# A change to a kernel

A Trainium2 kernel in Tile. Each change is traced through the code before it is run; then its result is given, and at the end why.

## The inputs

From the reference program:

~~~python
D_MODEL = 2048
BATCH = 1
SEQ = 256
DEPTH = 1
N_META = 16
CONV_W = D_MODEL // 2
N_CONV_GROUPS = 16
CONV_K = 3
RWKV_W = D_MODEL // 2
HEAD_N = 64
N_RWKV_HEADS = RWKV_W // HEAD_N
DECAY_LORA = 96
AAA_LORA = 96
GATE_LORA = 256
D_FF = 5632
FFN_K = 3
RMS_EPS = 1e-6
GN_EPS = 64e-5
DECAY_SCALE = math.exp(-0.5)
CONV_COLS = 3 * CONV_W
RWKV_COLS = 3 * RWKV_W + DECAY_LORA + AAA_LORA + GATE_LORA
IN_COLS = CONV_COLS + RWKV_COLS
N_MIXERS = 4
HEAD_DIM = 64
N_HEADS = D_MODEL // HEAD_DIM
N_KV_HEADS = N_HEADS // 4
GQA_GROUP = N_HEADS // N_KV_HEADS
WINDOW = 128
Q_BLOCK = 128
DIFF_HEADS = D_MODEL // (2 * HEAD_DIM)
DIFF_V_DIM = 2 * HEAD_DIM
HGRN_HEAD_DIM = 128
HGRN_HEADS = D_MODEL // HGRN_HEAD_DIM
HGRN_CHUNK = 64
IDX_HEADS = 16
IDX_DIM = 64
TOPK_MAX = 256
CONV_WIDTH = 3
NUM_BUCKETS = 32
MAX_DISTANCE = 128
N_SWA = len(range(0, DEPTH, N_MIXERS))
N_DIFF = len(range(1, DEPTH, N_MIXERS))
N_HGRN = len(range(2, DEPTH, N_MIXERS))
SWA_IN = sum(SWA_SPLITS)
def setup_inputs(seed=0):
    out = dict(first_inputs(seed))
    for name, value in second_inputs(seed + 1).items():
        if name != "x":
            out[name + "_2"] = value
    return out
def setup_inputs(seed=0):
    import zlib
    import numpy as np
    out = dict(_drawn_inputs(seed))
    spreads = {}
    factors = {'w_decay_up': 8.0, 'k_k': 7.489, 'ln_x_b': 3.223, 'swa_sinks_2': 5.346}
    for name, (base, spread) in spreads.items():
        noise = np.random.default_rng([zlib.crc32(name.encode()), seed]).standard_normal(out[name].shape)
        drawn = base * np.exp(spread * noise) if base else spread * noise
        out[name] = __import__('jax').numpy.asarray(drawn.astype(out[name].dtype))
    for name, factor in factors.items():
        out[name] = (out[name] * factor).astype(out[name].dtype)
    return out
~~~

## The kernel

This version passes the check below. Parts that the changes do not touch are left out, as marked.

~~~python
import math
from contextlib import ExitStack
import numpy as np
import concourse.bass as bass
import concourse.tile as tile
from concourse import mybir
from concourse._compat import with_exitstack
F32 = mybir.dt.float32
F32R = mybir.dt.float32r
AF = mybir.ActivationFunctionType
ALU = mybir.AluOpType
AX = mybir.AxisListType
PSUM = bass.MemoryType.PSUM
DRAM = bass.MemoryType.DRAM
P = 128
D = 2048
KB = D // P
SEQ = 256
META = 16
T = SEQ + META
T0 = 14
NT = T - T0
TC = T - 12
DFF = 5632
FB = DFF // P
CW = 1024
RW = 1024
RMS_EPS = 1e-6
GN_EPS = 64e-5
DECAY = math.exp(-0.5)
CH = 64
NCK = 5
NH = 32
LN_SHIFT = 16
PARTS = [(0, 12), (12, 12), (24, 12), (36, 8)]
UK = 2
TABLE_TANH = "exp_and_others"
TABLE_LN = "natural_log_exp_and_others"
TABLE_SILU = "silu_and_others"
class Meter:
    def __init__(self, eng, fixed, per):
        self._eng, self._fixed, self._per = eng, fixed, per
        self.spent = 0.0
    def __getattr__(self, name):
        f = getattr(self._eng, name)
        def call(o, *args, **kw):
            n = 1
            for s in o.shape[1:]:
                n *= s
            per = self._per * (6.0 if name == "reciprocal" else 1.0)
            if name != "dma_start":
                self.spent += self._fixed + per * n
            return f(o, *args, **kw)
        return call
class Weights:
    def __init__(self, nc, act, dve, pools, plan, nraw, nring, dk):
# ... lines 57 to 61 left out
        for w, col, ncols, k0, nk in plan:
            self.starts.append(len(self.units))
            for d in range(0, nk, dk):
                n = min(dk, nk - d)
                self.loads.append((w, col, ncols, k0 + d, n))
                for k in range(0, n, UK):
                    self.units.append((len(self.loads) - 1, k, k0 + d + k, min(UK, n - k), ncols))
        self.starts.append(len(self.units))
        self.raw, self.hi, self.lo = {}, {}, {}
        self.n_load = 0
        self.n_split = 0
    def load_to(self, j):
        while self.n_load < min(len(self.loads), j):
            w, col, ncols, k0, nk = self.loads[self.n_load]
            t = self.raw_pool.tile([P, nk * ncols], F32, tag="raw", name="raw")
            v = t.rearrange("p (k c) -> p k c", c=ncols)
            self.nc.sync.dma_start(v, w[k0 * P:(k0 + nk) * P, col:col + ncols].rearrange("(k p) c -> p k c", p=P))
            self.raw[self.n_load] = t
            self.n_load += 1
    def ensure(self, u):
        last = min(u, len(self.units) - 1)
        while self.n_split <= last:
# ... lines 84 to 87 left out
            hi = self.hi_pool.tile([P, nk * ncols], F32R, tag="hi", name="hi")
            lo = self.lo_pool.tile([P, nk * ncols], F32R, tag="lo", name="lo")
# ... lines 90 to 96 left out
def kernel_body(ctx, tc, a, out, dbg=None):
# ... lines 98 to 101 left out
    def dump(name, ap):
        if name in dbg:
            nc.sync.dma_start(dbg[name], ap)
    V = Meter(nc.vector, 0.07, 1.04e-3)
    A = Meter(nc.scalar, 0.10, 0.84e-3)
    G = Meter(nc.gpsimd, 0.19, 2.0e-3)
    PEM = Meter(nc.tensor, 0.01, 1.67e-3)
# ... lines 109 to 114 left out
    s_in = a["swa_w_in_2"][0]
    s_out = a["swa_w_out_2"][0]
    f_up = a["ffn_w_up_2"][0]
    f_dn = a["ffn_w_down_2"][0]
    stop = dbg.get("stop", 99)
    RC = 3 * CW
    def plan_cols(w, cols, k0=0, nk=KB, ncols=256):
        return [(w, c, ncols, k0, nk) for c in cols]
    order = [("R", 0), ("R", 1), ("C", 0), ("C", 1), ("R", 2), ("R", 3), ("C", 2), ("C", 3)]
    plan1 = [(w_in, RC + 3072, 192, 0, KB), (w_in, RC + 3264, 256, 0, KB)]
    for kind, jj in order:
        if kind == "R":
            plan1 += plan_cols(w_in, [RC + s * RW + jj * 256 for s in (1, 0, 2)])
        else:
            plan1 += plan_cols(w_in, [s * CW + jj * 256 for s in (1, 2, 0)])
    for half in range(2):
        plan1 += plan_cols(w_out, range(0, D, 256), half * 8, 8)
    def plan_ffn(wu, wd):
        pl = []
        for pi, (b0, nb) in enumerate(PARTS):
            for c in range(nb // 2):
                pl += plan_cols(wu, [b0 * P + c * 256, DFF + b0 * P + c * 256])
                if pi > 0 and c == 0:
                    pl += plan_cols(wd, range(0, D, 256), *PARTS[pi - 1])
        b0, nb = PARTS[-1]
        pl += plan_cols(wd, (0, 256), b0, nb - 2)
        pl += plan_cols(wd, (0, 256), b0 + nb - 2, 2)
        pl += plan_cols(wd, range(512, D, 256), b0, nb)
        return pl
    plan2 = plan_ffn(w_gu, w_dn)
    plan2 += plan_cols(s_in, (2048, 2304, 2560, 2816)) + plan_cols(s_in, range(0, D, 256))
    plan2 += plan_cols(s_out, (0, 256), 0, 14) + plan_cols(s_out, (0, 256), 14, 2)
    plan2 += plan_cols(s_out, range(512, D, 256))
    plan2 += plan_ffn(f_up, f_dn)
    right = ExitStack()
    def pool(stack, name, bufs, side=None, **kw):
        return stack.enter_context(tc.tile_pool(name=name, bufs=bufs, side=side, reuse_waits="tile", **kw))
    w1s = ExitStack()
    w1p = [pool(w1s, n, b, side="right") for n, b in (("raw1", 3), ("hi1", 6), ("lo1", 6))]
    mixs = ExitStack()
    mixp = pool(mixs, "mixp", 1, side="right")
    cst = pool(ctx, "cst", 1)
    xs = pool(ctx, "xs", 1)
    hpool = pool(ctx, "hpool", 1)
    dram = ctx.enter_context(tc.tile_pool(name="dscr", bufs=1, space=DRAM))
    acc_ps = ctx.enter_context(tc.tile_pool(name="accps", bufs=4, space=PSUM))
    bg_ps = ctx.enter_context(tc.tile_pool(name="bgps", bufs=4, space=PSUM))
    cur = {"W": Weights(nc, A, V, w1p, plan1, 3, 6, 4), "e": 0, "table": None}
    bg = []
    credit = [0.0, 0.0]
    def step(g):
        try:
            next(g)
        except StopIteration:
            bg.remove(g)
    def step_bg(unit_time):
        pe0 = PEM.spent
        credit[0] = min(2.0, credit[0] + unit_time)
        credit[1] = min(2.0, credit[1] + unit_time)
        for g in list(bg):
# ... lines 175 to 182 left out
            credit[1] -= A.spent - a0 - dp
    held = set()
    def hold(name):
        while name in held:
            yield
        held.add(name)
    def drain(*gs):
        while any(g in bg for g in gs):
            for g in list(bg) if held else gs:
                if g in bg:
                    step(g)
    def bps(name="bg"):
        return bg_ps.tile([P, 512], F32, tag="bg", name=name)
    evicts = []
    def evict(g):
        bg.insert(0, g)
        evicts.append(g)
    def gemm(widths, rhs_h, rhs_l, N, ps=None, start=True, stop=True, stagger=False):
        W, e = cur["W"], cur["e"]
        cur["e"] += 1
        u0, u1 = W.starts[e], W.starts[e + 1]
        k0 = W.units[u0][2]
        kl = W.units[u1 - 1][2] + W.units[u1 - 1][3] - 1
        if ps is None:
            while len(evicts) > 1:
                drain(evicts.pop(0))
            ps = [acc_ps.tile([P, 512], F32, tag="acc", name="acc") for _ in widths]
        cbs = []
        c0 = 0
        for m, pt in zip(widths, ps):
            cbs.append((c0, m, pt))
            c0 += m
        def run(u, some):
            _, _, uk0, unk, _ = W.units[u]
            for k in range(unk):
                kb = uk0 + k
                st = start and kb == k0
                sp = stop and kb == kl
                for c0, m, pt in some:
                    o = pt[:m, :N]
                    hi, lo = W.hi[u][:, k, c0:c0 + m], W.lo[u][:, k, c0:c0 + m]
                    nc.tensor.matmul(o, hi, rhs_h(kb), start=st, stop=False)
                    nc.tensor.matmul(o, hi, rhs_l(kb), start=False, stop=False)
                    nc.tensor.matmul(o, lo, rhs_h(kb), start=False, stop=sp)
            v0, a0 = V.spent, A.spent
            W.ensure(u + W.ahead + 1)
            t = unk * 3 * (N / 2400.0 + 0.0025) * len(some)
            credit[0] -= V.spent - v0
            credit[1] -= A.spent - a0
            step_bg(t)
        if stagger:
            W.ensure(u1 - 1)
            for cb in cbs:
                for u in range(u0, u1):
                    run(u, [cb])
        else:
            for u in range(u0, u1):
                W.ensure(u)
                run(u, cbs)
        for u in range(u0, u1):
            del W.hi[u], W.lo[u]
        return ps
    def need(name):
        if cur["table"] != name:
            nc.scalar.preload_act_table_set(name)
            cur["table"] = name
    def tanh(o, i, **kw):
        need(TABLE_TANH)
        A.activation(o, i, AF.Tanh, **kw)
    def ln_exp(o, i, scale, bias=None):
        need(TABLE_LN)
        A.activation(o, i, AF.Ln, scale=scale)
        if bias is None:
            A.activation(o, o, AF.Exp, scale=-0.5)
        else:
            A.activation(o, o, AF.Exp, scale=-0.5, bias=bias)
    def newton(y, x, half, t):
        A.activation(t, y, AF.Square)
        V.scalar_tensor_tensor(t, x, -half, t, op0=ALU.mult, op1=ALU.mult)
        V.scalar_tensor_tensor(y, t, 1.5, y, op0=ALU.add, op1=ALU.mult)
    def rsqrt_mean(r, ps, t):
        ln_exp(r, ps, 1.0 / D)
        newton(r, ps, 0.5 / D, t)
    def split_x(hi, lo, src):
        A.activation(hi, src, AF.Copy)
        V.tensor_tensor(lo, src, hi.bitcast(F32), op=ALU.subtract)
    ph0s = ExitStack()
    ph0 = pool(ph0s, "ph0", 1)
    cc = cst.tile([P, 384], F32, name="cc")
# ... lines 272 to 275 left out
    xt = [ph0.tile([P, D], F32, name=f"xt{g}") for g in range(2)]
    mt = ph0.tile([META, D], F32, name="mt")
    gr = ph0.tile([KB, P], F32, name="gr")
# ... lines 279 to 285 left out
    ones = cst.tile([P, P], F32, name="ones")
    V.memset(ones, 1.0)
    cvals = cst.tile([P, 4], F32, name="cvals")
# ... lines 289 to 291 left out
    pcol = cst.tile([P, 640], F32, name="pcol")
# ... lines 293 to 295 left out
    def param(name, src, nrows, width=P):
        pidx[name] = n_rows[0]
        off = 0
        while off < nrows:
            t, r = divmod(n_rows[0], P)
            n = min(P - r, nrows - off)
            row_loads.append((t, r, n, width, src, off))
            off += n
            n_rows[0] += n
# ... lines 305 to 319 left out
    def pc(name, i=0, rows=P):
        j = pidx[name] + i
        return pcol[:rows, j:j + 1]
    prow = [ph0.tile([P, P], F32, name=f"prow{t}") for t in range(ptiles)]
    for t in range(ptiles):
# ... lines 325 to 328 left out
    gcol = cst.tile([P, KB], F32, name="gcol")
# ... lines 330 to 332 left out
    xh = xs.tile([P, KB, T], F32R, tag="xh", name="xh")
    xl = xs.tile([P, KB, T], F32R, tag="xl", name="xl")
    h_dram = dram.tile([P, KB, T], F32, name="h_dram")
    hst = ph0.tile([P, KB, T], F32, name="hst")
    def load_x(k):
        pt = bps()
        transpose(pt[:, 0:META], mt[:, k * P:(k + 1) * P], ident[:META, :META])
        for g in range(2):
            transpose(pt[:, META + g * P:META + (g + 1) * P], xt[g][:, k * P:(k + 1) * P], ident)
        gk = gcol[:, k:k + 1]
        A.activation(xh[:, k, :], pt[:, :T], AF.Copy, scale=gk)
        V.scalar_tensor_tensor(xl[:, k, :], pt[:, :T], gk, xh[:, k, :].bitcast(F32), op0=ALU.mult, op1=ALU.subtract)
        if k % 2:
            V.tensor_copy(hst[:, k, :], pt[:, :T])
        else:
            A.activation(hst[:, k, :], pt[:, :T], AF.Copy)
    tb = ph0.tile([33, NH], F32, name="tb")
    ohm = ph0.tile([33, 384], F32, name="ohm")
# ... lines 351 to 353 left out
    dB = dram.tile([NH, 384], F32, name="dB")
# ... lines 355 to 359 left out
    rsb = hpool.tile([P, T], F32, tag="rs", name="rs_in")
    mu1 = cst.tile([P, 28], F32, name="mu1")
    wa_h = cst.tile([P, 16], F32, name="wa_h")
    ka_h = cst.tile([P, 16], F32, name="ka_h")
    def first_gen():
# ... lines 365 to 369 left out
        sst = ph0.tile([P, 3], F32, name="sst")
        junk = ph0.tile([P, D], F32, name="junk")
# ... lines 372 to 375 left out
        for i, (n, off) in enumerate(((META, 0), (P, META), (P, META + P))):
            dg = ph0.tile([P, P], F32, name=f"dg{i}")
# ... lines 378 to 394 left out
        ext = ph0.tile([32, 384], F32, name="ext")
        V.tensor_copy(ext, pe[0:32, 0:384])
        nc.gpsimd.dma_start(dB, ext)
    def mul(name, i=0, rows=P):
        j = pidx[name] + i
        return pcol[:rows, j:j + 1], mu1[:rows, j - pidx["mu_wd"]:j - pidx["mu_wd"] + 1]
    xa = lambda k: xh[:, k, :]
    xb = lambda k: xl[:, k, :]
    xac = lambda k: xh[:, k, 12:T]
    xbc = lambda k: xl[:, k, 12:T]
    fg = first_gen()
    bg.append(fg)
    credit[0] = credit[1] = 1e9
    pz = gemm([96, 96], xa, xb, T)
    drain(fg)
    credit[0] = credit[1] = 0.0
    ph0s.close()
    mixc = mixp.tile([P, 8, NT], F32, tag="m0", name="mixc")
    mixr = mixp.tile([P, 8, NT], F32, tag="m1", name="mixr")
# ... lines 414 to 417 left out
    zs = [rp1.tile([P, T + 1], F32, name=f"z{i}") for i in range(4)]
    for z in zs:
        V.memset(z[:, 0:1], 0.0)
    WL = 17 + 4 * 65
    escan = rp1.tile([P, WL], F32, name="escan")
    wst = [rp1.tile([P, WL], F32, name=f"wst{i}") for i in range(2)]
# ... lines 424 to 427 left out
    ARs = [rp1.tile([P, 2, NCK, 2, CH], F32, name=f"AR{i}") for i in range(2)]
    BKs = [rp1.tile([P, 2, NCK, 2, CH], F32, name=f"BK{i}") for i in range(2)]
    Vs = [rp1.tile([P, 2, NCK * CH], F32, name=f"V{i}") for i in range(2)]
# ... lines 431 to 434 left out
    rs2 = rp1.tile([P, TC], F32, name="rs2c")
    V.tensor_tensor(rs2, rsb[:, 12:], rsb[:, 12:], op=ALU.mult)
    wdt = rp1.tile([96, T], F32, name="wdt")
    adt = rp1.tile([96, T], F32, name="adt")
    sgt = rp1.tile([P, 2, T], F32, name="sgt")
    def meta_main(t):
        return t[:, 0:META], t[:, META:T].rearrange("p (c s) -> p c s", s=CH)
    def slots(t, prev):
        o = 0 if prev else 1
        return t[:, o:o + META], t[:, 17:].rearrange("p (c s) -> p c s", s=65)[:, :, o:o + CH]
    def shift(z, mu, mu_1, dst, rows=P):
        t1 = tmp.tile([P, T], F32, tag="t1", name="t1")
        A.activation(t1[:rows], z[:rows, 1:T + 1], AF.Copy, scale=mu_1)
        V.scalar_tensor_tensor(dst, z[:rows, 0:T], mu, t1[:rows], op0=ALU.mult, op1=ALU.add)
    def wa_gen(pz):
        for i in range(2):
            V.tensor_tensor(zs[i][:96, 1:], pz[i][:96, :T], rsb[:96], op=ALU.mult)
        yield
        m, m1 = mul("mu_wd", 0, 96)
        shift(zs[0], m, m1, wdt, 96)
        tanh(wdt, wdt)
        yield
        m, m1 = mul("mu_ad", 0, 96)
        shift(zs[1], m, m1, adt, 96)
        yield
    def gd_gen(pz):
        for i in range(2):
            V.tensor_tensor(zs[2 + i][:, 1:], pz[i][:, :T], rsb, op=ALU.mult)
        yield
        for i in range(2):
            m, m1 = mul("mu_gd", i)
            t2 = tmp.tile([P, T], F32, tag="k", name="t2")
            shift(zs[2 + i], m, m1, t2)
            tanh(t2, t2, scale=0.5)
            V.tensor_scalar(sgt[:, i, :], t2, 0.5, 0.5, op0=ALU.mult, op1=ALU.add)
            yield
    def co(h):
        return (h % 2) * P + (h // 2) * 64
    def rwkv(jj, ev):
        sl = jj % 2
        AR, BK, Vt = ARs[sl], BKs[sl], Vs[sl]
        wdu = rp2.tile([96, 256], F32, name="wdu")
        aau = rp2.tile([96, 256], F32, name="aau")
        gup = rp2.tile([P, 2, 256], F32, name="gup")
# ... lines 479 to 482 left out
        PC = rp2.tile([P, 2, NCK], F32, name="PC")
        bv = rp2.tile([P, 2, NT], F32, name="bv")
        Pm = [tmp.tile([P, WL], F32, tag="Pm", name="Pm") for _ in range(2)]
# ... lines 486 to 488 left out
        for p in range(2):
# ... lines 490 to 494 left out
            th[p] = tmp.tile([P, T], F32, tag="tw", name="th")
            ta[p] = tmp.tile([P, T], F32, tag="ta", name="ta")
# ... lines 497 to 500 left out
        for p in range(2):
            rec = tmp.tile([P, T], F32, tag="sq", name="rec")
            up = tmp.tile([P, T], F32, tag="t1", name="up")
            dn = tmp.tile([P, T], F32, tag="k", name="dn")
# ... lines 505 to 511 left out
            Pi[p] = tmp.tile([P, WL], F32, tag="Pi", name="Pi")
# ... lines 513 to 529 left out
        for p in range(2):
            j = 2 * jj + p
            kt = tmp.tile([P, T], F32, tag="k", name="kt")
# ... lines 533 to 535 left out
            sq = tmp.tile([P, T], F32, tag="sq", name="sq")
# ... lines 537 to 540 left out
            ssk = tmp.tile([P, T], F32, tag="sq", name="ssk")
            rn = tmp.tile([P, T], F32, tag="rn", name="rn")
            rt2 = tmp.tile([P, T], F32, tag="rt2", name="rt2", bufs=1)
            V.tensor_scalar(ssk, pn[:, :T], 1e-24, None, op0=ALU.max)
            ln_exp(rn, ssk, float(2.0 ** LN_SHIFT), c_ln)
            fac = tmp.tile([P, T], F32, tag="t1", name="fac")
            V.tensor_scalar(fac, ta[p], ka_h[:, j:j + 1], ka_h[:, 8 + j:9 + j], op0=ALU.mult, op1=ALU.add)
            k2[p] = tmp.tile([P, T], F32, tag="k2", name="k2")
# ... lines 549 to 552 left out
            kkn = tmp.tile([P, T], F32, tag="tw", name="kkn")
            V.scalar_tensor_tensor(kkn, kt, pc("k_k", j), rn, op0=ALU.mult, op1=ALU.mult)
            av = tmp.tile([P, T], F32, tag="t1", name="av")
            A.activation(av, ta[p], AF.Copy, scale=0.5, bias=0.5)
            b = tmp.tile([P, T], F32, tag="sq", name="b")
# ... lines 558 to 574 left out
        for p in range(2):
            j = 2 * jj + p
            rt = tmp.tile([P, T], F32, tag="k", name="rt")
# ... lines 578 to 583 left out
            rk = tmp.tile([P, T], F32, tag="sq", name="rk")
# ... lines 585 to 589 left out
            yield
        held.remove("tmp")
        ev["r_done"] = True
        def vgen():
            for p in range(2):
                while "tmp" in held:
                    yield
                j = 2 * jj + p
                m, m1 = mul("mu", 16 + j)
                shift(ev["v"][p], m, m1, Vt[:, p, 48:])
                V.tensor_tensor(bv[:, p, :], bv[:, p, :], Vt[:, p, 48 + T0:], op=ALU.mult)
                yield
        ev["vgen"] = vgen
        AS = rp2.tile([P, NCK, 4, P], F32, name="AS")
        for cs in ((0, 1), (2, 3), (4,)):
            pg = [bps(), bps()]
            for ci, c in enumerate(cs):
                for p in range(2):
                    for hh in range(2):
                        q = (2 * ci + p) * P
                        mm(pg[hh][:, q:q + P], BK[64 * hh:64 * hh + 64, p, c].rearrange("p s t -> p (s t)"),
                           AR[64 * hh:64 * hh + 64, p, c].rearrange("p s t -> p (s t)"), start=True, stop=True)
            nn = len(cs)
            for hh in range(2):
                V.tensor_tensor(AS[:, cs[0]:cs[0] + nn, 2 * hh:2 * hh + 2, :],
                                pg[hh][:, :2 * nn * P].rearrange("p (c h s) -> p c h s", s=P, h=2),
                                gmask[:, None, None, :].to_broadcast([P, nn, 2, P]), op=ALU.mult)
                yield
        yield from hold("inv")
        dA = dram.tile([36, 32, 32], F32, tag="dA", name="dA", bufs=2)
        dX = dram.tile([36, 32, 32], F32, tag="dX", name="dX", bufs=2)
# ... lines 621 to 624 left out
        AU = rp1.tile([36, 32, 32], F32, tag="AU", name="AU")
        X = rp1.tile([36, 32, 32], F32, tag="X", name="X")
# ... lines 627 to 631 left out
        for i in range(31):
            n, m = i + 1, 31 - i
            px = rp1.tile([36, 272], F32, tag="px", name="px")
# ... lines 635 to 644 left out
        TG = rp1.tile([64, 512], F32, name="TG")
# ... lines 646 to 659 left out
        A.activation(AS[0:32, 1:5, :, 32:64].rearrange("i c h t -> i (c h) t"),
                     p21[0:32].rearrange("i (u t) -> i u t", t=32), AF.Copy)
        held.remove("inv")
        yield
        S = None
        Yt = rp2.tile([P, 2, NT], F32, name="Yt")
        def tok(c):
            pt = bps()
            for p in range(2):
                transpose(pt[:, p * P:(p + 1) * P], BK[:, p, c].rearrange("p s t -> p (s t)"), ident)
                mm(pt[64:128, 256 + p * P:256 + (p + 1) * P], Vt[:, p, c * CH:(c + 1) * CH], ident,
                   start=True, stop=True)
            bt = rp2.tile([P, 256], F32, name="bt")
            uv = rp2.tile([P, 256], F32, name="uv")
            A.activation(bt, pt[:, 0:256], AF.Copy)
            A.activation(uv[64:128], pt[64:128, 256:512], AF.Copy)
            V.memset(uv[0:64], 0.0)
            return bt, uv
        nxt = tok(0)
        yield
        for c in range(NCK):
# ... lines 681 to 691 left out
            ws = rp2.tile([64, 2, 128], F32, name="ws")
# ... lines 693 to 704 left out
            if c + 1 < NCK:
# ... lines 706 to 709 left out
                Sn = rp2.tile([P, 2, 64], F32, name="S")
                pv = pS[:, 0:128].rearrange("p (a v) -> p a v", v=64)
                dec = PC[:, :, c:c + 1].to_broadcast([P, 2, 64])
                if S is None:
                    V.tensor_tensor(Sn, pv, dec, op=ALU.mult)
                else:
                    V.tensor_tensor(Sn, pv, S, op=ALU.add)
                    V.tensor_tensor(Sn, Sn, dec, op=ALU.mult)
            tt = 62 if c == 0 else 0
            n = CH - tt
            pY = bps()
# ... lines 721 to 725 left out
            for h in range(4):
                p, hh = h % 2, h // 2
                mm(pY[64 * hh:64 * hh + 64, p * 64:p * 64 + n], uv[:, co(h):co(h) + 64],
                   AS[:, c, h, 64 + tt:128], start=S is None, stop=S is None or p == 1)
            yo = 0 if c == 0 else 2 + (c - 1) * CH
            A.activation(Yt[:, :, yo:yo + n], pY[:, 0:128].rearrange("p (a t) -> p a t", t=64)[:, :, 0:n], AF.Copy)
            if c + 1 < NCK:
                S = Sn
            yield
        yield from hold("tmp")
        for p in range(2):
            j = 2 * jj + p
            pm = bps()
            mm(pm[:, :NT], bones, Yt[:, p, :], start=True, stop=True)
            yc = tmp.tile([P, NT], F32, tag="k", name="yc")
            V.scalar_tensor_tensor(yc, pm[:, :NT], -1.0 / 64, Yt[:, p, :], op0=ALU.mult, op1=ALU.add)
            sq = tmp.tile([P, NT], F32, tag="sq", name="sq2")
# ... lines 743 to 746 left out
            xe = tmp.tile([P, NT], F32, tag="sq", name="xe")
            rs = tmp.tile([P, NT], F32, tag="rn", name="rs2")
            rt2 = tmp.tile([P, NT], F32, tag="rt2", name="rt3", bufs=1)
            V.tensor_scalar(xe, pv[:, :NT], 1.0 / 64, GN_EPS, op0=ALU.mult, op1=ALU.add)
            ln_exp(rs, xe, 1.0)
            yield
            newton(rs, xe, 0.5, rt2)
            V.tensor_tensor(yc, yc, rs, op=ALU.mult)
            yield
            pgt = bps()
# ... lines 757 to 761 left out
            if p:
                held.remove("tmp")
            yield
    def conv_c(zc, pcg):
        for i in range(2):
            V.tensor_tensor(zc[i], pcg[i][:, :TC], rs2, op=ALU.mult)
        yield
    def conv_h(zc, phx, jj):
# ... lines 770 to 772 left out
        for i in range(2):
            j = 2 * jj + i
            t1 = tmp.tile([P, TC], F32, tag="t1c", name="t1c", bufs=1)
# ... lines 776 to 782 left out
    def conv_b(zc, pgb, jj):
        for i in range(2):
            V.tensor_tensor(mixc[:, 2 * jj + i, :], pgb[i][:, 2:TC], zc[i][:, :NT], op=ALU.mult)
        yield
    evict(wa_gen(pz))
    pz = gemm([P, P], xa, xb, T)
    evict(gd_gen(pz))
    rw, evs = {}, {}
    def zev(zz, pz, ev, nm):
        for i in range(2):
            V.tensor_tensor(zz[i][:, 1:], pz[i][:, :T], rsb, op=ALU.mult)
        ev[nm] = zz
        yield
    def z_free(ev, nm, g):
        while ev is not None and nm not in ev and g in bg:
            for o in list(bg) if held else [g]:
                if o in bg:
                    step(o)
    prev = (None, None)
    for kind, jj in order:
        if kind == "R":
            if jj >= 2:
                drain(rw[jj - 2])
            ev = {}
            if jj:
                z_free(evs[jj - 1], "r_done", rw[jj - 1])
            evs[jj] = ev
            rw[jj] = rwkv(jj, ev)
            bg.append(rw[jj])
            for s, nm in enumerate(("k", "r", "v")):
                pz = gemm([P, P], xa, xb, T)
                slot = (s + jj) % 2
                zz = [zs[2 * slot], zs[2 * slot + 1]]
                if nm == "r" and prev[0] is not None:
                    z_free(prev[0], "v_done", prev[1])
                if nm == "v":
                    z_free(ev, "k_done", rw[jj])
                evict(zev(zz, pz, ev, nm))
                if nm == "v":
                    def vg(ev=ev, g=rw[jj]):
                        while "vgen" not in ev or "v" not in ev:
                            yield
                        yield from ev["vgen"]()
                        ev["v_done"] = True
                    vgi = vg()
                    bg.append(vgi)
                    prev = (ev, vgi)
        else:
            zc = [tmp.tile([P, TC], F32, tag="zc", name="zc") for _ in range(2)]
# ... lines 832 to 834 left out
            for g in evicts:
                drain(g)
    cvs = xs.tile([P, 2, 8, NT], F32R, tag="xh", name="cvs")
    hpart = xs.tile([P, KB, NT], F32, tag="xl", name="hpart")
    for k in range(8):
        split_x(cvs[:, 0, k, :], cvs[:, 1, k, :], mixc[:, k, :])
    def ev_part(c, pm):
        for i in range(2):
            if i:
                A.activation(hpart[:, 2 * c + i, :], pm[i][:, :NT], AF.Copy)
            else:
                V.tensor_copy(hpart[:, 2 * c + i, :], pm[i][:, :NT])
        yield
    for c in range(8):
        pm = gemm([P, P], lambda k: cvs[:, 0, k, :], lambda k: cvs[:, 1, k, :], NT)
        evict(ev_part(c, pm))
    drain(*evicts)
    drain(*[rw[jj] for jj in range(4)])
    dump("mixc", mixc)
    dump("mixr", mixr)
# ... lines 855 to 858 left out
    hacc = hpool2.tile([P, KB, NT], F32, tag="hacc", name="hacc")
    sst_ = {}
    def ss_tile(name, n):
        t = hpool2.tile([P, T], F32, tag=name, name=name)
        G.memset(t[:, :n], RMS_EPS * D / P)
        return t[:, :n]
    W2 = Weights(nc, A, V, w2p, plan2, 3, 12, 8)
    rwh = mixp.tile([P, 8, NT], F32R, tag="m0", name="rwh")
    rwl = xs.tile([P, 8, NT], F32R, tag="xh", name="rwl")
# ... lines 868 to 870 left out
    def rstd(sss, n, name):
        pr = bps()
        for i, s in enumerate(sss):
            mm(pr[:, :n], ones, s, start=i == 0, stop=i == len(sss) - 1)
        r = hpool2.tile([P, T], F32, tag=name, name=name)
        t = hpool2.tile([P, T], F32, tag="rtmp", name="rtmp")
        rsqrt_mean(r[:, :n], pr[:, :n], t[:, :n])
        return r[:, :n]
    def square(tp, src, n):
        sq = tp.tile([P, n], F32, tag="sqn", name="sqn", bufs=3)
        A.activation(sq, src, AF.Square)
        return sq
    def ev_sum(acc, k0, pm, n, tp, add, ss, tail):
        for i in range(2):
            k = k0 + i
            if add is None:
                V.tensor_copy(acc[:, k, :], pm[i][:, :n])
            else:
                V.tensor_tensor(acc[:, k, :], add[:, k, :], pm[i][:, :n], op=ALU.add)
            if ss is not None:
                sq = square(tp, acc[:, k, :], n)
                if tail is not None:
                    tail.append(sq)
                else:
                    G.tensor_tensor(ss, ss, sq, op=ALU.add)
            yield
    def resid(acc, sss, hsrc, n, gpost, gpre, tp):
        r = rstd(sss, n, "rpost")
        nh = xs.tile([P, KB, n], F32R, tag="xh", name="nh")
        nl = xs.tile([P, KB, n], F32R, tag="xl", name="nl")
        ss2 = ss_tile("ss2", n)
        sqs = []
        for k in range(KB):
            m1 = tp.tile([P, n], F32, tag="m1", name="m1", bufs=3)
            eng = G if k % 3 else V
            eng.tensor_tensor(m1, acc[:, k, :], r, op=ALU.mult)
            V.scalar_tensor_tensor(acc[:, k, :], m1, pc(*gpost(k)), hsrc(k), op0=ALU.mult, op1=ALU.add)
# ... lines 908 to 911 left out
        def sums():
            for k in range(KB):
                sq = square(tp, acc[:, k, :], n)
                (V if k % 2 else G).tensor_tensor(ss2, ss2, sq, op=ALU.add)
                if k % 2:
                    yield
        g = sums()
        bg.append(g)
        return nh, nl, ss2, g
    def ffn(fp, tp, nh, nl, rs_of, n, N, conv, both, accd):
        nha = lambda k: nh[:, k, :]
        nla = lambda k: nl[:, k, :]
        nhu = lambda k: nh[:, k, n - N:]
        nlu = lambda k: nl[:, k, n - N:]
        fh, fl = {}, {}
        rs = []
        if both:
            zpad = [fp.tile([P, N + 2], F32, name=f"zpad{i}") for i in range(4)]
            for z in zpad:
                V.memset(z[:, 0:2], 0.0)
        def conv3(pz, cidx, slot, dst):
            if both:
                z = zpad[slot]
                V.tensor_tensor(z[:, 2:], pz[:, :N], rs[0], op=ALU.mult)
            else:
                z = tp.tile([P, N + 2], F32, tag="zg", name="zg")
                V.tensor_tensor(z, pz[:, :N + 2], rs[0], op=ALU.mult)
            t = tp.tile([P, N], F32, tag=f"cv{slot // 2}", name="cv", bufs=3)
            A.activation(t, z[:, 2:], AF.Copy, scale=pc(*cidx(2)))
            yield
            V.scalar_tensor_tensor(t, z[:, 1:N + 1], pc(*cidx(1)), t, op0=ALU.mult, op1=ALU.add)
            V.scalar_tensor_tensor(t, z[:, 0:N], pc(*cidx(0)), t, op0=ALU.mult, op1=ALU.add)
            dst.append(t)
        def ev_gate(pg, b, gt):
            if not rs:
                rs.append(rs_of())
            for i in range(2):
                yield from conv3(pg[i], (lambda tap, b=b + i: conv(0, tap, b)), i, gt)
                need(TABLE_SILU)
                A.activation(gt[i], gt[i], AF.Silu)
                yield
        def ev_up(pu, b, gt):
            for i in range(2):
                if both:
                    o = []
                    yield from conv3(pu[i], (lambda tap, b=b + i: conv(1, tap, b)), 2 + i, o)
                    ut = o[0]
                else:
                    ut = tp.tile([P, N], F32, tag="cv1", name="ut", bufs=3)
                    V.tensor_tensor(ut, pu[i][:, :N], rs[0][:, n - N:], op=ALU.mult)
                V.tensor_tensor(ut, ut, gt[i], op=ALU.mult)
                yield
                fh[b + i] = fp.tile([P, N], F32R, tag="fh", name="fh", bufs=14)
                fl[b + i] = fp.tile([P, N], F32R, tag="fl", name="fl", bufs=14)
                split_x(fh[b + i], fl[b + i], ut)
                yield
        fha = lambda k: fh[k]
        fla = lambda k: fl[k]
        ss = ss_tile("ssd", N)
        tail = []
        up_ev = None
        for pi, (b0, nb) in enumerate(PARTS):
            for c in range(nb // 2):
                b = b0 + 2 * c
                gt = []
                evict(ev_gate(gemm([P, P], nha, nla, n), b, gt))
                up_ev = ev_up(gemm([P, P], nhu, nlu, N), b, gt)
                evict(up_ev)
                if pi > 0 and c == 0:
                    for o in range(8):
                        pd = gemm([P, P], fha, fla, N)
                        evict(ev_sum(accd, 2 * o, pd, N, tp, accd if pi > 1 else None, None, None))
        pd0 = gemm([P, P], fha, fla, N, stop=False)
        pd1 = gemm([P, P], fha, fla, N, stop=False)
        drain(up_ev)
        gemm([P, P], fha, fla, N, ps=pd0, start=False)
        evict(ev_sum(accd, 0, pd0, N, tp, accd, ss, None))
        gemm([P, P], fha, fla, N, ps=pd1, start=False)
        evict(ev_sum(accd, 2, pd1, N, tp, accd, ss, None))
        for o in range(2, 8):
            pd = gemm([P, P], fha, fla, N, stagger=o == 7)
            evict(ev_sum(accd, 2 * o, pd, N, tp, accd, ss, tail if o == 7 else None))
        drain(*evicts)
        evicts.clear()
        return [ss] + tail
    N2 = SEQ
    with ExitStack() as st:
        tp = pool(st, "wo", 2)
        ssa = ss_tile("ssa", NT)
        tail = []
        for c in range(8):
            pm = gemm([P, P], lambda k: rwh[:, k - 8, :], lambda k: rwl[:, k - 8, :], NT, stagger=c == 7)
            evict(ev_sum(hacc, 2 * c, pm, NT, tp, hpart, ssa, tail if c == 7 else None))
        drain(*evicts)
        evicts.clear()
        cur["W"], cur["e"] = W2, 0
# ... lines 1008 to 1010 left out
    with ExitStack() as st:
        fp = pool(st, "f1", 1)
        tp = pool(st, "f1t", 2)
        dump("hacc", hacc)
        if stop <= 1:
            return
        hin = [None] * KB
        for k in range(4):
            hin[k] = tp.tile([P, NT], F32, tag="hin", name="hin", bufs=6)
            nc.scalar.dma_start(hin[k], h_dram[:, k, T0:])
        def hsrc(k):
            if k + 4 < KB:
                hin[k + 4] = tp.tile([P, NT], F32, tag="hin", name="hin", bufs=6)
                nc.scalar.dma_start(hin[k + 4], h_dram[:, k + 4, T0:])
            return hin[k]
        W2.ensure(7)
        nh, nl, ss2, sg = resid(hacc, [ssa] + tail, hsrc, NT, lambda k: ("g_post_mix", k),
                                lambda k: ("g_pre_ffn", k), tp)
        def rs_of():
            drain(sg)
            return rstd([ss2], NT, "rpre")
        accd = hp3.tile([P, KB, N2], F32, tag="accd", name="accd")
        ssd = ffn(fp, tp, nh, nl, rs_of, NT, N2, lambda w, tap, b: ("conv_ffn", tap * FB + b), False, accd)
        h1 = hacc[:, :, NT - N2:]
        W2.ensure(W2.starts[cur["e"]] + 7)
        nh, nl, ss2, sg = resid(accd, ssd, lambda k: h1[:, k, :], N2, lambda k: ("g_post_ffn", k),
                                lambda k: ("norm_g", k), tp)
        drain(sg)
    with ExitStack() as st:
        ap = pool(st, "at", 1)
        tp = pool(st, "att", 2)
        nha = lambda k: nh[:, k, :]
        nla = lambda k: nl[:, k, :]
        sink = ap.tile([P, NH], F32, name="sink")
        sk = a["swa_sinks_2"]
        nc.gpsimd.dma_start(sink, bass.AP(tensor=sk.tensor, offset=sk.offset, ap=[[0, P], [1, NH]]))
        biases = {}
        def load_bias(i):
            t = tp.tile([P, 4, 256], F32, tag="bias", name="bias", bufs=2)
            nc.gpsimd.dma_start(t, bass.AP(tensor=dB.tensor, offset=dB.offset + 4 * i * 384,
                                           ap=[[1, P], [384, 4], [1, 256]]))
            biases[i] = t
        kT = ap.tile([P, 8, N2], F32, name="kT")
        vT = ap.tile([P, 4, N2], F32, name="vT")
        vt = ap.tile([P, 2, 512], F32, name="vt")
        of = hpool2.tile([P, KB, N2], F32, tag="hacc", name="of")
        rq = ap.tile([P, N2], F32, name="rq")
        rs = []
        def ev_k(c, pk):
            if not rs:
                rs.append(rstd([ss2], N2, "rpre"))
                V.tensor_scalar(rq, rs[0], 0.125, None, op0=ALU.mult)
            for i in range(2):
                b = 2 * c + i
                for hh in range(2):
                    V.tensor_tensor(kT[64 * hh:64 * hh + 64, 2 * b + hh, :], pk[i][64 * hh:64 * hh + 64, :N2],
                                    rs[0][64 * hh:64 * hh + 64], op=ALU.mult)
                yield
            if c == 1:
# ... lines 1070 to 1073 left out
        def ev_v(c, pv):
            for i in range(2):
                V.tensor_tensor(vT[:, 2 * c + i, :], pv[i][:, :N2], rs[0], op=ALU.mult)
                yield
            if c == 1:
                for g in range(2):
                    pt = bps()
                    for b in range(4):
                        transpose(pt[:, b * P:(b + 1) * P], vT[:, b, g * P:(g + 1) * P], ident)
                    A.activation(vt[:, g, :], pt, AF.Copy)
                    yield
# ... lines 1085 to 1088 left out
        def attn(i, pq):
            r2 = "p (b t) -> p b t"
            qT = tp.tile([P, 2, N2], F32, tag="qT", name="qT")
# ... lines 1092 to 1096 left out
            sb = tp.tile([P, 4, 384], F32, tag="sb", name="sb")
            mx = tp.tile([P, 2, 4], F32, tag="mx", name="mx")
            for x, (q0, nk, dst, boff) in enumerate(((128, 256, 0, 0), (0, 128, 256, 128))):
                pS = [bps(), bps()]
                for pr in range(2):
# ... lines 1102 to 1104 left out
                for hh in range(2):
                    V.tensor_tensor(sb[:, hh:4:2, dst:dst + nk],
                                    pS[hh][:, :2 * nk].rearrange("p (h k) -> p h k", k=nk),
                                    bias[:, hh:4:2, boff:256], op=ALU.add)
                yield
                V.tensor_reduce(mx[:, x, :], sb[:, :, dst:dst + nk], axis=AX.X, op=ALU.max)
                yield
            if i + 2 < 8:
# ... lines 1113 to 1115 left out
            nm = tp.tile([P, 2, 4], F32, tag="nm", name="nm")
            V.tensor_scalar(nm, mx, -1.0, None, op0=ALU.mult)
            es = tp.tile([P, 2, 4], F32, tag="es", name="es")
            V.tensor_tensor(es, skb, mx, op=ALU.subtract)
            den = tp.tile([P, 2, 4], F32, tag="den", name="den")
            need(TABLE_LN)
            A.activation(es, es, AF.Exp)
            yield
            for h in range(4):
                A.activation(sb[:, h, 0:256], sb[:, h, 0:256], AF.Exp, bias=nm[:, 0, h:h + 1],
                             accum_out=den[:, 0, h:h + 1])
                A.activation(sb[:, h, 256:384], sb[:, h, 256:384], AF.Exp, bias=nm[:, 1, h:h + 1],
                             accum_out=den[:, 1, h:h + 1])
                if h % 2:
                    yield
            V.tensor_tensor(den, den, es, op=ALU.add)
            V.reciprocal(den, den)
            for h in range(4):
                V.tensor_scalar(sb[:, h, 0:256], sb[:, h, 0:256], den[:, 0, h:h + 1], None, op0=ALU.mult)
                V.tensor_scalar(sb[:, h, 256:384], sb[:, h, 256:384], den[:, 1, h:h + 1], None, op0=ALU.mult)
                if h == 1:
                    yield
            yield
            PT = tp.tile([P, 4, 384], F32, tag="PT", name="PT", bufs=1)
            for kb in range(3):
                pt = bps()
                for h in range(4):
                    transpose(pt[:, h * P:(h + 1) * P], sb[:, h, kb * P:(kb + 1) * P], ident)
                src = pt.rearrange("p (h q) -> p h q", q=P)
                dst = PT[:, :, (256, 0, 128)[kb]:(256, 0, 128)[kb] + P]
                if kb == 1:
                    V.tensor_copy(dst, src)
                else:
                    A.activation(dst, src, AF.Copy)
                yield
            pO = bps()
            for h in range(4):
                pr, hh = divmod(h, 2)
                o = pO[64 * hh:64 * hh + 64, pr * 256:(pr + 1) * 256]
                mm(o[:, 0:128], vt[:, 0, i * 64:(i + 1) * 64], PT[:, h, 128:256], start=True, stop=True)
                mm(o[:, 128:256], vt[:, 0, i * 64:(i + 1) * 64], PT[:, h, 256:384], start=True, stop=False)
                mm(o[:, 128:256], vt[:, 1, i * 64:(i + 1) * 64], PT[:, h, 0:128], start=False, stop=True)
            V.tensor_copy(of[:, 2 * i:2 * i + 2, :].rearrange("p b (q t) -> p (b q) t", t=P)[:, :, ::-1],
                          pO.rearrange("p (b t) -> p b t", t=P))
            yield
        ags = []
        for i in range(8):
            pq = gemm([P, P], nha, nla, N2)
            g = attn(i, pq)
            ags.append(g)
            evict(g)
            if i >= 1:
                drain(ags[i - 1])
        oh = xs.tile([P, KB, N2], F32R, tag="xh", name="oh")
        ol = xs.tile([P, KB, N2], F32R, tag="xl", name="ol")
        for k in range(14):
            split_x(oh[:, k, :], ol[:, k, :], of[:, k, :])
        oha = lambda k: oh[:, k, :]
        ola = lambda k: ol[:, k, :]
        evicts.clear()
        pm0 = gemm([P, P], oha, ola, N2, stop=False)
        pm1 = gemm([P, P], oha, ola, N2, stop=False)
        drain(*ags)
        for k in range(14, 16):
            split_x(oh[:, k, :], ol[:, k, :], of[:, k, :])
        dump("of", of)
        acc2 = hpool2.tile([P, KB, N2], F32, tag="hacc", name="acc2")
        ss = ss_tile("ssa", N2)
        tail = []
        gemm([P, P], oha, ola, N2, ps=pm0, start=False)
        evict(ev_sum(acc2, 0, pm0, N2, tp, None, ss, None))
        gemm([P, P], oha, ola, N2, ps=pm1, start=False)
        evict(ev_sum(acc2, 2, pm1, N2, tp, None, ss, None))
        for c in range(2, 8):
            pm = gemm([P, P], oha, ola, N2, stagger=c == 7)
            evict(ev_sum(acc2, 2 * c, pm, N2, tp, None, ss, tail if c == 7 else None))
        drain(*evicts)
        evicts.clear()
        W2.ensure(W2.starts[cur["e"]] + 7)
        nh, nl, ss2, sg = resid(acc2, [ss] + tail, lambda k: accd[:, k, :], N2, lambda k: ("norm_g", 16 + k),
                                lambda k: ("norm_g", 32 + k), tp)
        drain(sg)
    h2 = acc2
    dump("h2", h2)
    accf = hp3.tile([P, KB, N2], F32, tag="accd", name="accf")
    with ExitStack() as st:
        fp = pool(st, "f2", 1)
        tp = pool(st, "f2t", 2)
        ssf = ffn(fp, tp, nh, nl, lambda: rstd([ss2], N2, "rpre"), N2, N2,
                  lambda w, tap, b: ("ffn_conv", tap * 2 * FB + w * FB + b), True, accf)
        r = rstd(ssf, N2, "rpost")
        for q in range(4):
            for k in range(4 * q, 4 * q + 4):
                m1 = tp.tile([P, N2], F32, tag="m1", name="m1", bufs=3)
                (G if k % 3 else V).tensor_tensor(m1, accf[:, k, :], r, op=ALU.mult)
                V.scalar_tensor_tensor(accf[:, k, :], m1, pc("norm_g", 48 + k), h2[:, k, :], op0=ALU.mult, op1=ALU.add)
            for g in range(2):
# ... lines 1213 to 1215 left out
                ot = tp.tile([P, 512], F32, tag="ot", name="oto", bufs=4)
                A.activation(ot, pt, AF.Copy)
                nc.sync.dma_start(out[0, g * P:(g + 1) * P, q * 512:(q + 1) * 512], ot)
def constants():
# ... lines 1220 to 1235 left out
    hot[32, ~ok] = 1.0
    return {"c_mat": cm, "c_hot": hot}
_INS = ["x", "meta_tokens", "g_pre_mix", "w_in", "conv_w", "mu_rwkv", "w_decay_up", "w0", "a_up", "a0", "g_up",
        "k_k", "k_a", "r_k", "ln_x_w", "ln_x_b", "w_out", "g_post_mix", "g_pre_ffn", "w_gate_up", "conv_ffn",
        "w_down", "g_post_ffn", "rel_bias_table_2", "norm_g_2", "ffn_w_up_2", "ffn_conv_2", "ffn_w_down_2",
        "swa_w_in_2", "swa_w_out_2", "swa_sinks_2"]
def kernel(**inputs):
    import concourse.bacc as bacc
    from concourse.bass_utils import run_bass_kernel_spmd
    nc = bacc.Bacc("TRN2", target_bir_lowering=False, num_devices=1)
    arrays, aps = {}, {}
    src = {name: np.ascontiguousarray(inputs[name]) for name in _INS}
    src.update(constants())
    for name, arr in src.items():
        arrays[f"in_{name}_dram"] = arr
        aps[name] = nc.dram_tensor(f"in_{name}_dram", arr.shape, mybir.dt.from_np(arr.dtype),
                                   kind="ExternalInput").ap()
    out = nc.dram_tensor("out_0_dram", (1, SEQ, D), F32, kind="ExternalOutput").ap()
    with tile.TileContext(nc) as tc:
        kernel_body(tc, aps, out)
    r = run_bass_kernel_spmd(nc, [arrays], core_ids=[0])
    return r.results[0]["out_0_dram"]
~~~

## The check

Each version is built for the chip and then run in the instruction-level simulator with its race detector on. The run must end, and the outputs must be finite and agree with the reference within bounds. A version can fail by a data race, a semaphore race, a deadlock, NaN or inf, wrong values, a read of memory that it has not written, or a refusal by the build. The simulator fills memory that was never written with NaN and refuses most reads of bytes that still belong to an earlier tile. Tile gives a tile its slot at its first write; tiles of one tag take their slots in the order in which the code first writes them, while other ready work may be reordered; a deadlock over slots is found when the kernel is built. The race detector takes semaphore waits and drains, with what follows from them, as order. Queue order serves between TensorE's matmuls and transposes, except in the row-tile case below; on another engine it does not order a compute instruction's write after an earlier compute instruction's read, whatever the distance. It also counts as data races, when nothing orders them, two engines on one PSUM bank and 32-partition quadrant, reads included; two matmuls from different row tiles of one tiling mode into one bank and quadrant; and two Pool instructions in which different Q7 cores both read or both write the same 16 partitions, the cores being counted from each operand's start partition. A wait on an engine's compute instruction covers its earlier compute instructions. Most reads of SBUF or PSUM bytes last written under another tensor's name are refused, padding included.

## Change 1, to the kernel above

~~~diff
--- before.py
+++ after.py
@@ -929,14 +929,15 @@
             zpad = [fp.tile([P, N + 2], F32, name=f"zpad{i}") for i in range(4)]
             for z in zpad:
                 V.memset(z[:, 0:2], 0.0)
-        def conv3(pz, cidx, slot, dst):
+        def scaled(pz, slot):
             if both:
-                z = zpad[slot]
-                V.tensor_tensor(z[:, 2:], pz[:, :N], rs[0], op=ALU.mult)
-            else:
-                z = tp.tile([P, N + 2], F32, tag="zg", name="zg")
-                V.tensor_tensor(z, pz[:, :N + 2], rs[0], op=ALU.mult)
-            t = tp.tile([P, N], F32, tag=f"cv{slot // 2}", name="cv", bufs=3)
+                V.tensor_tensor(zpad[slot][:, 2:], pz[:, :N], rs[0], op=ALU.mult)
+                return zpad[slot]
+            z = tp.tile([P, N + 2], F32, tag="zg", name="zg")
+            V.tensor_tensor(z, pz[:, :N + 2], rs[0], op=ALU.mult)
+            return z
+        def conv3(z, cidx, tag, dst):
+            t = tp.tile([P, N], F32, tag=tag, name="cv", bufs=3)
             A.activation(t, z[:, 2:], AF.Copy, scale=pc(*cidx(2)))
             yield
             V.scalar_tensor_tensor(t, z[:, 1:N + 1], pc(*cidx(1)), t, op0=ALU.mult, op1=ALU.add)
@@ -945,20 +946,26 @@
         def ev_gate(pg, b, gt):
             if not rs:
                 rs.append(rs_of())
+            zz = [scaled(pg[i], i) for i in range(2)]
+            yield
             for i in range(2):
-                yield from conv3(pg[i], (lambda tap, b=b + i: conv(0, tap, b)), i, gt)
+                yield from conv3(zz[i], (lambda tap, b=b + i: conv(0, tap, b)), "cv0", gt)
                 need(TABLE_SILU)
                 A.activation(gt[i], gt[i], AF.Silu)
                 yield
         def ev_up(pu, b, gt):
+            us = []
+            if both:
+                zz = [scaled(pu[i], 2 + i) for i in range(2)]
+            else:
+                for i in range(2):
+                    us.append(tp.tile([P, N], F32, tag="cv1", name="ut", bufs=3))
+                    V.tensor_tensor(us[i], pu[i][:, :N], rs[0][:, n - N:], op=ALU.mult)
+            yield
             for i in range(2):
                 if both:
-                    o = []
-                    yield from conv3(pu[i], (lambda tap, b=b + i: conv(1, tap, b)), 2 + i, o)
-                    ut = o[0]
-                else:
-                    ut = tp.tile([P, N], F32, tag="cv1", name="ut", bufs=3)
-                    V.tensor_tensor(ut, pu[i][:, :N], rs[0][:, n - N:], op=ALU.mult)
+                    yield from conv3(zz[i], (lambda tap, b=b + i: conv(1, tap, b)), "cv1", us)
+                ut = us[i]
                 V.tensor_tensor(ut, ut, gt[i], op=ALU.mult)
                 yield
                 fh[b + i] = fp.tile([P, N], F32R, tag="fh", name="fh", bufs=14)
@@ -1136,6 +1143,7 @@
                 if h == 1:
                     yield
             yield
+            yield from hold("PT")
             PT = tp.tile([P, 4, 384], F32, tag="PT", name="PT", bufs=1)
             for kb in range(3):
                 pt = bps()
@@ -1155,6 +1163,7 @@
                 mm(o[:, 0:128], vt[:, 0, i * 64:(i + 1) * 64], PT[:, h, 128:256], start=True, stop=True)
                 mm(o[:, 128:256], vt[:, 0, i * 64:(i + 1) * 64], PT[:, h, 256:384], start=True, stop=False)
                 mm(o[:, 128:256], vt[:, 1, i * 64:(i + 1) * 64], PT[:, h, 0:128], start=False, stop=True)
+            held.remove("PT")
             V.tensor_copy(of[:, 2 * i:2 * i + 2, :].rearrange("p b (q t) -> p (b q) t", t=P)[:, :, ::-1],
                           pO.rearrange("p (b t) -> p b t", t=P))
             yield
@@ -1164,8 +1173,8 @@
             g = attn(i, pq)
             ags.append(g)
             evict(g)
-            if i >= 1:
-                drain(ags[i - 1])
+            if i >= 2:
+                drain(ags[i - 2])
         oh = xs.tile([P, KB, N2], F32R, tag="xh", name="oh")
         ol = xs.tile([P, KB, N2], F32R, tag="xl", name="ol")
         for k in range(14):
~~~

### Trace

1. Hunks in order.
 - (a) `conv3` is split. `scaled(pz, slot)` does the PSUM-to-SBUF multiply into `zpad[slot]` or a `zg` tile; `conv3` now takes `z` and a tag.
 - (b) `ev_gate` calls `scaled` for both halves, yields, then runs the taps on tag `cv0`. `ev_up` also evicts both halves first, into `zpad[2..3]` or two `cv1` tiles held in `us`.
 - (c) `attn` takes `hold("PT")` before the one-buffer `PT` tile.
 - (d) `held.remove("PT")` follows the `pO` matmuls.
 - (e) The `attn` loop drains `ags[i - 2]` from i = 2 on, where it drained `ags[i - 1]` from i = 1 on.

2. Hunk (a), operands. `V.tensor_tensor(zpad[slot][:, 2:], pz[:, :N], rs[0], op=ALU.mult)` has one PSUM input, one SBUF input and an SBUF output. The Trainium skill's PSUM page allows a Vector instruction at most one tensor input from PSUM, so this is legal. Shapes: with `both`, N = 256 on each side. Otherwise n = 258, so `z` is N + 2 = 258 wide and `rs[0]` has 258 columns. Columns 0:2 of `zpad` are memset before the first use. Every byte that the taps read has a writer.

3. Hunk (b), `zg`, two buffers. Does allocating both halves before reading either stall? The first gate fills two slots. The second gate's two tiles reuse them after the taps of the first, and those are emitted earlier: at the next gate `gemm`, `evicts` is [gate 0, up 0], and `while len(evicts) > 1: drain(evicts.pop(0))` finishes gate 0. Two live tiles in two slots close the question.

4. Tags `cv0` and `cv1`, `bufs=3`. Gate c holds two `gt` tiles, which up c reads. Gate c+1 needs a third slot, then one of the first two. The `gemm` for up c+1 finds [up c, gate c+1] and drains up c; `held` is empty in `ffn`, so `drain` steps only `gs`. All reads of the old `gt` are thus emitted before gate c+1 writes. For `us`, up c holds two tiles and up c+1 starts after up c is drained. No cycle arises.

5. Could `ev_up` read `gt[i]` before `ev_gate` appends it, given that `bg.insert(0, g)` puts up in front? After `evict(up_ev)`, the next `gemm` pops gate c and drains it before any `step_bg`. At the end of the last part the order is the same: the `gemm` for `pd0` drains the gate and `drain(up_ev)` follows. `rs[0]` is appended in gate 0, which is also drained first. The `zpad` slots 0, 1 and 2, 3 stay disjoint between gate and up.

6. Hunks (c) and (d). While "PT" is held, `drain` steps `list(bg)`. Take g5 draining at the start of `gemm` 7, with g6 in front in `bg`. If g5 then takes "PT", its three `kb` yields let g6 step about three times: query eviction, scores, maxima. Tags `qT`, `sb` and `mx` have two buffers by the pool default, g4 is finished, and two heads fit. If g6 reached `hold("PT")`, it would yield until g5 removes the name; `drain` advances both, so no endless loop follows. `held.remove` comes after the last read of `PT` in program order, so the next `PT` write waits on readers already emitted.

7. Hunk (e), trips by hand.
 - i = 1: previously g0 was drained after `gemm` 1; now it is not.
 - i = 2: `gemm` 2 finds [g0, g1] at least, drains g0 and leaves g1; then `drain(ags[0])` is empty work.
 - i = 4: `gemm` 4 drains g2, and `drain(ags[2])` is again empty.
 - i = 7: `gemm` 7 drains g5, runs its matmuls with g6 in the background, then evicts g7 and calls `drain(ags[5])`, which does nothing.
 After the loop g7 is untouched, and g6 is finished only if `step_bg` carried it through during `gemm` 7. Before the change `drain(ags[6])` finished it.

8. Who reads g6's output next? The loop `for k in range(14): split_x(oh[:, k, :], ol[:, k, :], of[:, k, :])` follows with no drain between. Head group i writes `of[:, 2 * i:2 * i + 2, :]`, so g6 writes k = 12 and 13, inside 0..13. The later `drain(*ags)` stands after the `pm0` and `pm1` gemms, and the second `split_x` loop redoes only k = 14, 15. `evicts.clear()` also removes the drain that the `pm0` gemm would have made. The only thing that can put g6's write ahead of the read is its background progress.

9. Does g6 finish in `gemm` 7? That gemm has 16 k-blocks in units of two, so 8 calls of `step_bg`. Each adds 2·3·(256/2400 + 0.0025)·2 ≈ 1.3 of credit, with a cap of 2. Printed yields in `attn`: four for scores and maxima, one after `es`, two for exponentials, two for scaling, three for `PT`, one at the end, so 13 at least. At one step a call, 8 steps plus about three from step 6 leave it short. The metered Vector work of one group is near 8, and the weight splits take part of the total of 10.5. The stepping lines of `step_bg` are left out, and `credit[1] -= A.spent - a0 - dp` shows that PE time is credited back, so completion is not excluded. The hold on `PT` serves overlapping groups, which only matters if a group outlives its gemm.

10. What the early read meets. `of` takes tag `hacc` of `hpool2`, a region that earlier held another tile under that tag. If g6 has not emitted its copy, `split_x` at k = 12 reads bytes of `of` that nothing wrote under that name. Tile orders accesses by emission, so no wait on a later writer is placed before the read. The read is refused, before any value comparison.

11. PSUM slots after the loop. `acc` has four buffers, held by the `pq` pairs of g6 and g7. `pm0` takes g6's pair, whose reads come early in g6; `pm1` takes g7's pair, read while `pm0` steps the background. That part closes.

12. Weighing. The `ffn` split and the `PT` hold are ordered by the lines quoted. The change removes the only explicit finish of g6 before its blocks 12 and 13 are read. The forecast is a refused read of unwritten `of` columns; a pass remains possible if the unseen stepping of `step_bg` completes g6 in time.

Verdict before the run: it reads memory that it has not written, or goes out of bounds (chance of passing: 27 in 100).

### Result

The version read memory that it had not written, or went out of bounds.

~~~text
RuntimeError: Attempt to read data for sbuf tensor of_17783 (id: 2797) accessed memory that's potentially conflicting with
  - hacc_7136 (line 859, id: 1149)
~~~

## Trying a fix

Steps 7, 8 and 10 found it: `of_17783` (id 2797) is read while g6's blocks still belong to `hacc_7136` (line 859, id 1149). A repair must finish `ags[6]` before the first `split_x` loop, leaving g7 in flight for `pm0` and `pm1`; `drain(*ags)` already covers blocks 14 and 15.

~~~diff
--- before.py
+++ after.py
@@ -1176,4 +1176,5 @@
             if i >= 2:
                 drain(ags[i - 2])
+        drain(ags[6])
         oh = xs.tile([P, KB, N2], F32R, tag="xh", name="oh")
         ol = xs.tile([P, KB, N2], F32R, tag="xl", name="ol")
~~~

With `drain(ags[6])` every writer of `of` blocks 0 to 13 is emitted before `split_x` reads them. While g6 holds "PT", g7 may step too, but two groups fit the two-buffer tags and g7 yields at `hold("PT")` until the name is removed. `pm1` still takes g7's `acc` pair after g7's background progress, as in the passing kernel. The remaining risk is the second `ffn`, with `both` set, which the refusal may have kept from running. Chance of passing: 91 in 100.

The patched version passed the check.

The run confirms that finishing g6 ahead of the split closes the refusal, and that `ffn` with `both` passes; the patched version was not run on a chip. It cures the fault: it restores the explicit finish of g6 and leaves the later drains of the earlier groups as the change made them. "A repair must finish `ags[6]` before the first `split_x` loop" is too strict: before k = 12 suffices. The `PT` hold was not tested alone.

## Why change 1 failed

Tile records dependencies in emission order, so a write emitted after a read gives that read nothing to wait for; the rule rests on the code and the message. Before the change, `drain(ags[i - 1])` protected these lines: at i = 7 it finished g6. A chip would be harmed too (not run): blocks 12 and 13 of `oh` and `ol` would be built from leftover `hacc` values, and the second loop redoes only 14 and 15.

The trace in hindsight. Steps 7 and 8 decided it, and step 10 gave the form of the refusal.

Step 9's "near 8" is unsupported: the printed Vector operations of one group sum to about 5.7 by `Meter`, and the query eviction is left out. Its 1.3 per call, 8 calls, 10.5 total and 13 yields recount correctly. Its doubt whether `step_bg` would finish g6 rested on left-out lines; the result settles that it did not. Step 11's closing of the PSUM slots also leans on left-out lines of `attn`; the patched version's pass bears it out. No second fault showed.

To carry over. When a software-pipelined loop drains one generator later than before, list which generators are still open at loop exit and check every read after the loop, by index range, against what each open one has yet to write.
